# A change to a kernel

A Trainium2 kernel in raw Bass. Each change is traced through the code before it is run; then its result is given, and at the end why.

## The inputs

From the reference program:

~~~python
D_MODEL = 2048
BATCH = 1
SEQ = 512
DEPTH = 1
SB_HEADS = 8
SB_HEAD_DIM = 128
SB_WIDTH = SB_HEADS * SB_HEAD_DIM
SB_BLOCK = 128
HG_HEADS = 8
HG_KEY_DIM = 128
HG_VAL_DIM = 128
HG_K_WIDTH = HG_HEADS * HG_KEY_DIM
HG_V_WIDTH = HG_HEADS * HG_VAL_DIM
HG_CHUNK = 64
IN_COLS = 3 * SB_WIDTH + 2 * HG_K_WIDTH + 2 * HG_V_WIDTH + 2 * D_MODEL
D_FF = 5632
CONV_WIDTH = 3
EPS = 1e-6
kernel_name = "hybrid_stickbreaking_hgrn2_convffn"
_drawn_inputs = setup_inputs
def setup_inputs(seed: int = 0) -> dict:
    key = jax.random.key(seed)
    ks = jax.random.split(key, 16)
    f32 = jnp.float32
    nrm = lambda k, shape, s: jax.random.normal(k, shape, f32) * s
    return {
        "x": nrm(ks[0], (BATCH, SEQ, D_MODEL), 1.0),
        "g_mix": 1.0 + nrm(ks[1], (DEPTH, D_MODEL), 0.02),
        "w_in": nrm(ks[2], (DEPTH, D_MODEL, IN_COLS), D_MODEL ** -0.5),
        "g_q": 1.0 + nrm(ks[3], (DEPTH, SB_HEAD_DIM), 0.02),
        "g_k": 1.0 + nrm(ks[4], (DEPTH, SB_HEAD_DIM), 0.02),
        "lb_logits": nrm(ks[5], (DEPTH + 1, HG_K_WIDTH), 0.5),
        "g_hg_out": 1.0 + nrm(ks[6], (DEPTH, HG_VAL_DIM), 0.02),
        "p_a": nrm(ks[7], (DEPTH, SB_WIDTH, D_MODEL), SB_WIDTH ** -0.5),
        "p_b": nrm(ks[8], (DEPTH, HG_V_WIDTH, D_MODEL), HG_V_WIDTH ** -0.5),
        "w_o": nrm(ks[9], (DEPTH, D_MODEL, D_MODEL), D_MODEL ** -0.5),
        "g_ffn": 1.0 + nrm(ks[10], (DEPTH, D_MODEL), 0.02),
        "w_up": nrm(ks[11], (DEPTH, D_MODEL, 2 * D_FF), D_MODEL ** -0.5),
        "conv_w": nrm(ks[12], (DEPTH, CONV_WIDTH, 2 * D_FF), CONV_WIDTH ** -0.5),
        "conv_b": nrm(ks[13], (DEPTH, 2 * D_FF), 0.02),
        "w_down": nrm(ks[14], (DEPTH, D_FF, D_MODEL), D_FF ** -0.5),
    }
def setup_inputs(seed=0):
    import zlib
    import numpy as np
    out = dict(_drawn_inputs(seed))
    spreads = {}
    factors = {'g_mix': 4.102,
     'g_q': 28.393,
     'g_k': 26.674,
     'lb_logits': 2.908,
     'g_hg_out': 8.0,
     'g_ffn': 13.263,
     'conv_b': 13.085}
    for name, (base, spread) in spreads.items():
        noise = np.random.default_rng([zlib.crc32(name.encode()), seed]).standard_normal(out[name].shape)
        drawn = base * np.exp(spread * noise) if base else spread * noise
        out[name] = __import__('jax').numpy.asarray(drawn.astype(out[name].dtype))
    for name, factor in factors.items():
        out[name] = (out[name] * factor).astype(out[name].dtype)
    return out
~~~

## The kernel

This version passes the check below. Parts that the changes do not touch are left out, as marked.

~~~python
import numpy as np
import concourse.bass as bass
from concourse import mybir
F32 = mybir.dt.float32
F32R = mybir.dt.float32r
I32 = mybir.dt.int32
ALU = mybir.AluOpType
ACT = mybir.ActivationFunctionType
P = 128
SEQ = 512
DM = 2048
KT = DM // P
# ... lines 13 to 18 left out
UK = 8
UC = UK * P
WSLOTS = 4
LEAD = 2
NB = SEQ // P
SUB = [2, 8, 32]
# ... lines 25 to 33 left out
GROUP = 4
GATES = 2 * KT
GATE_TILES = 8
GATE_PAIRS = (GATES - GATE_TILES) // 2
PAIR_SLOTS = GATE_PAIRS * (KT // 2)
START_G = UNITS1
# ... lines 40 to 45 stand in the diff
KP = KT // 2
CYCLE = KP + GROUP
RING = 6
SC = 4 * P
WC = 7 * P
GROUPS_F = [[0, 1]] + [list(range(4 * g + 2, 4 * g + 6)) for g in range(10)] + [[FT - 2, FT - 1]]
# ... lines 52 to 56 left out
def feed_forward_slots():
# ... lines 58 to 62 left out
    for f in range(FT):
# ... lines 64 to 66 left out
        elif f >= 6:
# ... lines 68 to 81 left out
UPS = [sum(t[0] == "up" for t in TABLE[NPRE:n]) for n in range(SLOTS + 1)]
START_F = [TABLE.index(("up", f, 0)) for f in range(FT)]
assert [t[1] for t in TABLE[:NPRE]] == [f for f in range(3) for _ in range(KP)] and NPRE % RING == 0
assert SLOTS == 528
DOWNS = sorted((d, c) for t in TABLE if t[0] == "down" for c, d, _, _, last in t[1] if last)
assert END == min(part[1] for t in TABLE[START_F[-1] + CYCLE:] for part in t[1])
assert [d for d, c in DOWNS] == list(range((len(GROUPS_F) - 1) * KT + 8))
# ... lines 89 to 103 left out
P_MIX, P_FFN, P_CONV = 0, KT, 2 * KT
P_LB0 = P_CONV + 2 * FT * 4
P_LB1 = P_LB0 + HEADS
P_GQ = P_LB1 + HEADS
P_GK, P_GH = P_GQ + 1, P_GQ + 2
NPAR = P_GQ + 3
# ... lines 110 to 115 stand in the diff
    def did(self, ins):
        ins.then_inc(self.sem, 1)
        self.n += 1
    def wait(self, back=0):
        self.eng.wait_ge(self.sem, self.base + (self.n - back))
def build_program(nc, x_t, wstream, wgates, wslots, wfirst, params, out_t):
    gates_dram = nc.dram_tensor("gates_scratch", (KT, 2, P, SEQ), F32, kind="Internal").ap()
    sums_dram = nc.dram_tensor("sums_scratch", (NGATE + NPRE, P, WC), F32, kind="Internal").ap()
    base = (nc.sbuf_base + 63) // 64 * 64
    T = SEQ * 4
    def sb(name, cols, at, dt=F32):
        return nc.alloc_sbuf_tensor_at(name, [P, cols], dt, offset=base + at)
    w_raw = [sb(f"w_raw{j}", UC, 8 * UC * j) for j in range(WSLOTS)]
    w_lo = [sb(f"w_lo{j}", UC, 8 * UC * j, F32R) for j in range(WSLOTS)]
    w_hi = [sb(f"w_hi{j}", UC, 8 * UC * j + 4 * UC, F32R) for j in range(WSLOTS)]
    g_raw = [sb(f"g_raw{j}", WC, 4 * WC * j) for j in range(RAWS)]
    g_hi = [sb(f"g_hi{j}", WC, 4 * WC * (RAWS + 2 * j), F32R) for j in range(PLACES)]
    g_lo = [sb(f"g_lo{j}", WC, 4 * WC * (RAWS + 2 * j + 1), F32R) for j in range(PLACES)]
    assert 4 * WC * (RAWS + 2 * PLACES) <= 8 * WSLOTS * UC
    R1 = 12 * WSLOTS * UC
    R2 = R1 + 2 * KT * T
    R3 = R2 + KT * T
    R4 = R3 + KT * T
# ... lines 139 to 141 left out
    m_raw = sb("m_raw", KT * SEQ, R1 + KT * T)
    m_lo = sb("m_lo", KT * SEQ, R1 + KT * T, F32R)
    x_in = sb("x_in", KT * SEQ, R2)
    y_raw = sb("y_raw", KT * SEQ, R2)
    y_lo = sb("y_lo", KT * SEQ, R2, F32R)
    x_sq = sb("x_sq", KT * SEQ, R3)
    y_hi = sb("y_hi", KT * SEQ, R3, F32R)
    NZ = ROW[4]
    za = sb("za", NZ, R3)
    SP = NZ + 3 * P
# ... lines 152 to 155 left out
    assert 13 * P == SP and 4 * NZ + 8 * SP <= 12 * NZ + 4 * (SEQ + 2 * P)
    xl = sb("xl", len(SUB) * STAGE4, R3)
    assert len(SUB) * STAGE4 <= 3 * NZ
# ... lines 159 to 162 left out
    qn_hi, qn_lo = sb("qn_hi", SEQ, 32 * 1024, F32R), sb("qn_lo", SEQ, 32 * 1024 + T, F32R)
    kn_hi, kn_lo = (sb(n, 2 * P, 32 * 1024 + 2 * T + j * 8 * P, F32R) for j, n in enumerate(("kn_hi", "kn_lo")))
    assert 2 * T + 16 * P <= 8 * NP
    S = sb("S", NB * SEQ, at)
    cq = sb("cq", 6 * P, at + NB * T)
    kc = sb("kc", SEQ, at + NB * T + 4 * 6 * P)
    pre = sb("pre", SEQ, at + NB * T + 4 * 6 * P + T)
    suf = sb("suf", SEQ, at + NB * T + 4 * 6 * P + 2 * T)
    assert at + NB * T + 4 * 6 * P + 3 * T <= R4
    tile = [R4 + j * T for j in range(12)]
# ... lines 173 to 178 left out
    assert 8 * TOP + 8 * P <= 8 * 1024
    sq_lo = sb("sq_lo", SEQ, tile[4], F32R)
    sq_hi = sb("sq_hi", SEQ, 32 * 1024 + 8 * NP, F32R)
    t_at = [R3 + j * 4 * T for j in range(4)] + [32 * 1024, 40 * 1024, tile[0], tile[4]]
# ... lines 183 to 190 left out
    c0 = R4 + 12 * T
    lmask = sb("lmask", 64 + len(SUB) * VC4, c0)
    c1 = c0 + 4 * (64 + len(SUB) * VC4)
    ident = sb("ident", P, c1)
    ntri_r = sb("ntri_r", P, c1 + 4 * P, F32R)
    nones_r = sb("nones_r", P, c1 + 8 * P, F32R)
    mask = sb("mask", P, c1 + 12 * P)
    ones_r = sb("ones_r", P, c1 + 20 * P, F32R)
    c1 += 24 * P
    K = 1024
    ring_at = [0, 7 * K, 14 * K, 21 * K, R1 + 46 * K, R1 + 53 * K]
    w4_two = [sb(f"w4_two{j}", 4 * WC, ring_at[2 * j]) for j in range(RING // 2)]
    w4_raw = [w4_two[j // 2][:, 2 * WC * (j % 2):2 * WC * (j % 2) + WC] for j in range(RING)]
    w4_lo = [sb(f"w4_lo{j}", WC, a, F32R) for j, a in enumerate(ring_at)]
    w4_hi = [sb(f"w4_hi{j}", WC, a + 4 * WC, F32R) for j, a in enumerate(ring_at)]
    VC = 7 * HALF
    kp_at = [R2 + 8 * VC * j for j in range(4)] + [32 * K, R1, R1 + 32 * K, R1 + 14 * K]
    v_parts = [sb(f"v_parts{j}", 2 * VC, a, F32R) for j, a in enumerate(kp_at)]
    v_hi, v_lo = [t[:, 0:VC] for t in v_parts], [t[:, VC:2 * VC] for t in v_parts]
    assert 32 * K + 8 * VC + T <= R1 and kp_at[3] + 8 * VC + 4 * T <= R4 and R1 + 64 * K == R2
    vr_at = [R4 - 4 * T, R4 - 2 * T, tile[2]]
# ... lines 212 to 218 stand in the diff
    s_lo = [sb(f"s_lo{j}", SEQ, a + T, F32R) for j, a in enumerate(s_at)]
    PAD = 2
    a_pad = [sb("a_gate", SEQ + PAD, tile[8]), sb("a_val", SEQ + PAD, tile[8] + T + 32)]
    y_gate, y_val = sb("y_gate", SEQ, tile[10] + 64), sb("y_val", SEQ, tile[11] + 64)
    stage = [sb(f"stage{j}", SEQ, c0 + 64 + T * j) for j in range(STAGES)]
    assert c0 + 64 + STAGES * T <= c1
    stage_end = [sb(f"stage_end{j}", SEQ, R2 + T * j) for j in range(END_STAGES)]
    part_sum = sb("part_sum", LAST * SEQ, R2 + T * END_STAGES)
    last_out = sb("last_out", LAST * SEQ, R2 + T * (END_STAGES + LAST))
# ... lines 228 to 231 left out
    c0 = c1
    ones = sb("ones", P, c0)
    c0 += 4 * P
    par = sb("par", NPAR, c0)
    c0 = (c0 + 4 * NPAR + 31) // 32 * 32
    lb = sb("lb", 4 * HEADS, c0)
    c0 += 16 * HEADS
    gq_s = sb("gq_s", 1, c0)
    wait_cell = sb("wait_cell", 1, c0 + 32)
    first_cell = sb("first_cell", 1, c0 + 64)
    c0 += 96
    assert base + c0 <= nc.sbuf_usable_end
    ntri, nones, nmask = (sb(n, P, tile[j]) for j, n in enumerate(("ntri", "nones", "nmask")))
    banks = nc.alloc_psum_tensor("bank", [P, 8 * SEQ], F32)
    bank = [banks[:, j * SEQ:(j + 1) * SEQ] for j in range(8)]
    Z = bank[2:6]
    misc_a, misc_b = bank[6], bank[7]
# ... lines 249 to 255 stand in the diff
    par_mix_in, par_in = sem("par_mix_in"), sem("par_in")
    x_arrived = [sem(f"x_arrived{j}") for j in range(len(XS))]
    half_in = [sem(f"half_in{j}") for j in range(HALVED)]
    half_hi, half_ready = sem("half_hi"), sem("half_ready")
    const_step, const_ready = sem("const_step"), sem("const_ready")
    u_hi_ready, u_ready, x_sq_ready = sem("u_hi_ready"), sem("u_ready"), sem("x_sq_ready")
    sumsq_ready, rms_sum, rms_ms, rms_rs, rms_step = (
        sem(n) for n in ("sumsq_ready", "rms_sum", "rms_ms", "rms_rs", "rms_step"))
# ... lines 264 to 277 left out
    u_raw_ready, t_hi_ready, t_kp_ready = sem("u_raw_ready"), sem("t_hi_ready"), sem("t_kp_ready")
    gw_step, gw_sums, gate_step = sem("gw_step"), sem("gw_sums"), sem("gate_step")
    sums_step = [[sem(f"sums_step{j}_{lane}") for lane in range(LANES)] for j in range(4)]
    gate_stored = [sem(f"gate_stored{j}") for j in range(2)]
    y_hi_ready, y_ready = sem("y_hi_ready"), sem("y_ready")
# ... lines 283 to 304 left out
    def cols(t, j, n=SEQ):
        return t[:, bass.ds(j * n, n)] if not isinstance(j, int) else t[:, j * n:(j + 1) * n]
# ... lines 307 to 371 left out
    def gate_unit(k):
        return WSLOTS + START_P + KP * (k + 1)
# ... lines 374 to 383 left out
    def down_bank(d):
        if d >= END:
            return bank[2 + d % GROUP]
        return bank[(7, 0, 1, 7)[d % GROUP] if wide(d // GROUP + 2) else GROUP + d % GROUP]
    with nc.Block() as block:
        @block.sync
        def _(sp_):
            def load_unit(n, slot):
                sp_.dma_start(w_raw[slot][:, :], wstream[n, :, :]
                              if isinstance(n, int) else wstream[bass.ds(n, 1), :, :]
                              .rearrange("o p c -> (o p) c")).then_inc(w_in_slot[slot], 16)
            def load_slot(n, ring):
                sp_.dma_start(w4_raw[ring][:, 0:SC], wslots[n, :, :]
# ... lines 397 to 399 left out
            def load_half(n, half):
                here = slice(half * HC, (half + 1) * HC)
                sp_.dma_start(w_raw[n][:, here], wstream[n, :, here]).then_inc((half_in, w_in_slot)[half][n], 16)
            sp_.dma_start(par[:, 0:KT], params[:, 0:KT]).then_inc(par_mix_in, 16)
            load_half(0, 0)
            for e, (k0, k1) in enumerate(XS):
                sp_.dma_start(x_in[:, k0 * SEQ:k1 * SEQ], x_t[:, k0 * SEQ:k1 * SEQ]).then_inc(x_arrived[e], 16)
# ... lines 407 to 412 left out
                if k1 == UK:
                    load_half(2, 0)
                if k1 == UK + 2:
                    load_half(2, 1)
            sp_.dma_start(par[:, KT:NPAR], params[:, KT:NPAR]).then_inc(par_in, 16)
            load_unit(3, 3)
            with sp_.Fori(1, START_P // WSLOTS) as r:
                for slot in range(WSLOTS):
                    sp_.wait_ge(unit_done, r * WSLOTS + (slot + 1))
                    load_unit(r * WSLOTS + slot, slot)
# ... lines 423 to 433 stand in the diff
                    sp_.dma_start(g_raw[raw][:, 0:SC], wgates[j // 2, :, :]).then_inc(g_raw_in[raw], 16)
            for slot in range(WSLOTS):
                if slot == 0:
                    sp_.wait_ge(w_ready, START2 - 1)
                else:
                    sp_.wait_ge(w_ready, START2)
                    sp_.wait_ge(unit_done, START2 + slot + 1)
                load_unit(START_P + slot, slot)
            with sp_.Fori(START2 // WSLOTS + 1, START4 // WSLOTS) as r:
                for slot in range(WSLOTS):
                    sp_.wait_ge(unit_done, r * WSLOTS + (slot + 1))
                    load_unit(r * WSLOTS + (slot - PAIR_SLOTS), slot)
            for lane in range(LANES):
                sp_.wait_ge(sums_step[3][lane], 16 * ((NGATE + NPRE) // LANES))
            for n in range(NPRE):
                if n < RING:
                    sp_.wait_ge(unit_done, WSLOTS + START4 - WSLOTS + min(n, WSLOTS - 1) + 1)
                else:
                    sp_.wait_ge(slot_done, n - RING + 1)
                sp_.dma_start(w4_raw[n % RING][:, :], sums_dram[NGATE + n, :, :]).then_inc(w4_in[n % RING], 16)
            with sp_.Fori(NPRE // RING, SLOTS // RING) as r:
                for ring in range(RING):
                    sp_.wait_ge(slot_done, r * RING + (ring + 1 - RING))
# ... lines 457 to 459 left out
            for e in range(d + 1 - STAGES, d + 1):
                _, done, value = stage_of(e)
                sp_.wait_ge(done, value)
            sp_.wait_ge(slot_done, SLOTS - RING)
            sp_.dma_start(part_sum[:, :], out_t[:, c * SEQ:]).then_inc(part_sum_in, 16)
            sp_.wait_ge(last_ready, 1)
            sp_.dma_start(out_t[:, c * SEQ:(c + 1) * SEQ], last_out[:, 0:SEQ]).then_inc(last_stored, 16)
            for half in range(2):
                at_ = SEQ + HALF * half
                sp_.wait_ge(last_ready, 2 + half)
                sp_.dma_start(out_t[:, c * SEQ + at_:c * SEQ + at_ + HALF],
                              last_out[:, at_:at_ + HALF]).then_inc(last_stored, 16)
            sp_.wait_ge(last_stored, 16 * 3)
        @block.gpsimd
        def _(pool):
# ... lines 475 to 520 left out
            for turn in range(batches + 3):
                if turn < HEADS:
                    pool.wait_ge(unit_done, WSLOTS + turn * HEAD_UNITS + 10)
# ... lines 524 to 531 left out
            for g in range(GATES):
                if g == GATES - 2:
                    for j in range(2):
                        pool.wait_ge(gate_stored[j], 16 * 2)
                    pool.wait_ge(unit_done, gate_unit(GATE_PAIRS - 1) - 1)
# ... lines 537 to 549 left out
            with pool.Fori(0, KT // 2 - 1) as r:
                for j in range(2):
                    pool.wait_ge(tile_out, r * 2 + (2 + TILES3 + j + 1))
                    pool.dma_start(cols(out_t, r * 2 + j), hb[j][:, :]).then_inc(h_stored[j], 16)
                    pool.dma_start(xr[j][:, :], cols(x_t, r * 2 + (j + 2))).then_inc(xr_in[j], 16)
            for j in range(2):
                c = KT - 2 + j
                pool.wait_ge(tile_out, 2 + TILES3 + c + 1)
                pool.dma_start(cols(out_t, c), hb[j][:, :]).then_inc(h_stored[j], 16)
# ... lines 559 to 562 left out
            for d, c in DOWNS[:-LAST]:
                buf, done, _ = stage_of(d)
                pool.wait_ge(down_out, GROUP + d + 1)
# ... lines 566 to 575 left out
        def _(act):
            steps = Steps(act, act_step)
            def split_hi(n, slot, arrived):
                act.wait_ge(w_in_slot[slot], arrived)
                act.wait_ge(unit_done, n + 1)
                act.activation(w_hi[slot][:, :], w_raw[slot][:, :], ACT.Copy).then_inc(w_hi_ready, 1)
            def split_ahead(start, i, body, p):
                q = p + LEAD
                before = PAIR_SLOTS if start >= START_P else 0
# ... lines 585 to 595 left out
            def first_hi(n, half):
                here = slice(half * HC, (half + 1) * HC)
                act.wait_ge((half_in, w_in_slot)[half][n], 16)
                act.activation(w_hi[n][:, here], w_raw[n][:, here],
                               ACT.Copy).then_inc((half_hi, w_hi_ready)[half], 1)
# ... lines 601 to 638 left out
            def squares_of(x):
                steps.did(act.activation(sq[:, :], x, ACT.Square))
                steps.wait()
                act.activation(sq_hi[:, :], sq[:, :], ACT.Copy).then_inc(sq_hi_ready, 1)
            def head_steps(i, hh, p):
# ... lines 644 to 652 left out
                def values(k):
                    act.wait_ge(vt_done, per(2, k))
                    act.activation(v_tok[:, :], misc_b[:, :], ACT.Copy)
                    act.activation(v_hi2[:, :], misc_b[:, 0:2 * P], ACT.Copy).then_inc(vt_ready, 1)
# ... lines 657 to 668 left out
                if p == (8 if late else 4):
                    inv_sqrt_start(ms_ready, nth("k"), rs_ready)
                    if per(1, 0) >= ROUNDED:
                        act.wait_ge(qk_ready, per(2, 1))
                        act.activation(qn_hi[:, :], qn[:, :], ACT.Copy).then_inc(prod_hi_ready, 1)
                if late and p == 9:
                    values(1)
                if p == 6 + 3 * late:
                    if per(1, 0) >= ROUNDED:
                        act.wait_ge(qk_ready, per(2, 2))
                        act.activation(kn_hi[:, :], kn[:, 0:2 * P], ACT.Copy).then_inc(prod_hi_ready, 1)
# ... lines 680 to 687 left out
                if p == 7 + 3 * late:
                    act.wait_ge(sp_ready, per(1, 1))
                    act.wait_ge(later_ready, per(1, 1))
                    act.activation(sp_hi[:, :], sp[:, :], ACT.Copy).then_inc(sp_hi_ready, 1)
# ... lines 692 to 704 left out
                if p == 12 + late:
                    act.wait_ge(mix_done, per(2, 1))
                    act.activation(cols(y_raw, per(1, 0)), misc_a[:, :], ACT.Copy).then_inc(act_step, 1)
                    steps.n += 1
                if p == 12 + late:
                    values(2)
                    act.wait_ge(prod_ready, per(2, 2))
                    act.activation(prod_hi[:, :], prod[:, :], ACT.Copy).then_inc(prod_hi_ready, 1)
# ... lines 713 to 716 left out
                if p == 16 + late:
                    act.wait_ge(lev_done, per(2, 2))
                    act.activation(S[:, P:SEQ], Z[2][:, 0:3 * P], ACT.Copy)
                    act.activation(S[:, SEQ + 2 * P:2 * SEQ], Z[3][:, 0:2 * P], ACT.Copy)
                    act.activation(S[:, 2 * SEQ + 3 * P:3 * SEQ], Z[3][:, 2 * P:3 * P],
                                   ACT.Copy).then_inc(cross_ready, 1)
                if p == 18 + late:
                    act.wait_ge(sel_ready, per(2, 2))
                    for b in range(2):
                        ins = act.activation(S_hi[:, ROW[b]:ROW[b + 1]], S[:, b * SEQ + b * P:(b + 1) * SEQ],
                                             ACT.Copy)
                    ins.then_inc(S_hi_ready, 1)
                if p == 19 + late:
                    act.wait_ge(mix_done, per(2, 2))
                    act.activation(cols(y_raw, per(1, HEADS)), misc_b[:, :], ACT.Copy)
# ... lines 732 to 741 left out
                        if early and p in (2, 4):
                            split_ahead(0, i, BODY1, hh * HEAD_UNITS + p + 1)
                        if not i == hh == 0:
                            head_steps(i, hh - 1, HEAD_UNITS + p)
                        head_steps(i, hh, p)
            for i in range(HEADS // HEADS_PER_BODY):
# ... lines 748 to 758 stand in the diff
            def gate_copy(k):
                act.wait_ge(gate_step, GATE_STEPS * k)
                for c, b in enumerate(gate_banks(k)):
                    if c < 6:
                        act.wait_ge(early_done, 6 * k + c + 1)
                    else:
                        act.wait_ge(unit_done, gate_unit(k))
                    act.activation(g_parts.rearrange("p (a x) -> p a x", a=2)[:, :, 2 * c * SEQ + HALF:2 * c * SEQ + SEQ],
                                   bank[b].rearrange("p (a c) -> p a c", a=2), ACT.Copy).then_inc(p1_ready, 1)
            def high_sums(kp):
                act.wait_ge(t_ready, kp + 1)
                act.activation(t_hi[kp][:, :], t_raw[:, :], ACT.Copy).then_inc(t_hi_ready, 1)
            YC = GROUP * SEQ
            def y_high(c):
# ... lines 773 to 776 left out
                act.wait_ge(unit_done, gate_unit(GATE_PAIRS - 2) + c + 1)
                act.activation(y_hi[:, c * YC:(c + 1) * YC], y_raw[:, c * YC:(c + 1) * YC],
                               ACT.Copy).then_inc(y_hi_ready, 1)
# ... lines 780 to 789 left out
            for j in range(PAIR_SLOTS):
# ... lines 791 to 794 left out
                else:
                    if j + 2 == PAIR_SLOTS:
                        act.wait_ge(w_ready, START2)
                    split_ahead(START_P, 0, 0, j)
# ... lines 799 to 806 left out
            with act.Fori(0, KT // 2) as i:
                for c in range(2):
                    for p in range(2):
                        split_ahead(START2, i, 2 * 2, 2 * c + p)
# ... lines 811 to 813 left out
                        if p == 1:
                            act.wait_ge(m_raw_ready, i * 2 + (c + 1))
                            act.activation(cols(m_hi, i * 2 + c), cols(m_raw, i * 2 + c),
                                           ACT.Copy).then_inc(m_hi_ready, 1)
            def tile3(c):
# ... lines 819 to 823 left out
                act.activation(v_raw[i % 3][:, at_:at_ + SEQ], hb[c % 2][:, :], ACT.Copy,
                               scale=col(par, P_FFN + c)).then_inc(v_raw_ready, 1)
                act.activation(sq[:, :], hb[c % 2][:, :], ACT.Square).then_inc(h_sq_ready, 1)
            def hi_kp(i):
                act.wait_ge(t_ready, KP + i + 1)
                act.activation(v_hi[i][:, 0:3 * HALF], v_raw[i % 3][:, 0:3 * HALF], ACT.Copy)
                act.activation(v_hi[i][:, 3 * HALF:VC], t_raw[:, :], ACT.Copy).then_inc(v_hi_ready, 1)
            def hi_slot(n):
                if exists(n):
# ... lines 833 to 837 left out
                    width = WC if is_up(n) else SC
                    act.activation(w4_hi[ring][:, 0:width], w4_raw[ring][:, 0:width], ACT.Copy).then_inc(w4_hi_ready, 1)
# ... lines 840 to 848 left out
            act.wait_ge(unit_done, WSLOTS + START4 - 2)
# ... lines 850 to 855 left out
            def p1_copy(n, f):
# ... lines 857 to 860 left out
                elif f > 0:
                    act.wait_ge(up_out, 1)
                b0 = 4 * (f == 1)
                act.activation(g_sum[:, 0:HALF], bank[b0][:, 0:HALF], ACT.Copy).then_inc(p1_ready, 1)
            def low_halves(f, late):
                if late:
                    act.wait_ge(slot_done, START_F[f] + KP)
                    act.wait_ge(s_raw_ready, f)
                    act.activation(part_list(late_sum, 4), bank_halves(EARLY, 7, 1),
                                   ACT.Copy).then_inc(low_copied, 1)
                else:
                    act.wait_ge(early_done, 6 * WIDE_PAIRS + f - WIDE + 1)
                    act.wait_ge(up_out, f - 1)
                    act.activation(part_list(early_sum, EARLY), bank_halves(0, EARLY, 1),
                                   ACT.Copy).then_inc(low_copied, 1)
# ... lines 876 to 888 left out
            def s_high(n, f):
                act.wait_ge(s_raw_ready, (f + 1))
                act.activation(s_hi[f % 8][:, :], s_raw[f % 8][:, :], ACT.Copy).then_inc(s_hi_ready, 1)
            def take_down(n, d, slots_done):
# ... lines 893 to 897 left out
                act.activation(stage_of(d)[0][:, :], down_bank(d)[:, :], ACT.Copy).then_inc(down_out, 1)
            act.sem_inc(down_out, GROUP)
            def position(n):
# ... lines 901 to 913 left out
                if at_ == 1:
                    act.wait_ge(sumsq_ready, 2)
                    act.activation(h_sq_hi[:, :], og[:, :], ACT.Copy).then_inc(x_sq_ready, 1)
                if at_ == 2:
                    act.wait_ge(unit_done, WSLOTS + START4)
# ... lines 919 to 983 left out
        def _(dve):
            steps = Steps(dve, dve_step)
            def split_lo(n, slot):
                dve.wait_ge(w_hi_ready, n + 1)
                dve.tensor_tensor(w_lo[slot][:, :], w_raw[slot][:, :], w_hi[slot][:, :].bitcast(F32),
                                  ALU.subtract).then_inc(w_ready, 1)
# ... lines 990 to 1000 left out
            def first_lo(n, half):
                here = slice(half * HC, (half + 1) * HC)
                dve.wait_ge((half_hi, w_hi_ready)[half], n + 1)
                dve.tensor_tensor(w_lo[n][:, here], w_raw[n][:, here], w_hi[n][:, here].bitcast(F32),
                                  ALU.subtract).then_inc((half_ready, w_ready)[half], 1)
# ... lines 1006 to 1149 left out
            def head_steps(i, hh, p, taken=False):
                def per(a, b):
                    return i * (HEADS_PER_BODY * a) + (hh * a + b)
                def take(t, out):
                    dve.wait_ge(unit_done, per(HEAD_UNITS, WSLOTS + (4 if late and t < 2 else 2 * t + 2)))
                    b = t if late and t < 4 else (hh * HEAD_TILES + t) % 2
                    dve.tensor_tensor(out, bank[b][:, :], r_tok[:, :], ALU.mult).then_inc(tile_out, 1)
# ... lines 1157 to 1303 left out
                if p == 23:
                    yb = cols(y_raw, per(1, HEADS))
# ... lines 1306 to 1309 left out
            def take_first(i, hh):
                t = hh * HEAD_TILES
                steps.wait()
                dve.wait_ge(unit_done, i * BODY1 + hh * HEAD_UNITS + WSLOTS + 2)
                dve.tensor_tensor(qn[:, :], bank[t % 2][:, :], r_tok[:, :], ALU.mult).then_inc(tile_out, 1)
# ... lines 1315 to 1340 left out
            def gate_tile(t):
# ... lines 1342 to 1344 left out
                dve.wait_ge(unit_done, WSLOTS + START_G + 2 * t + 2)
                dve.tensor_tensor(g_out[j][:, :], bank[t % 2][:, :], r_tok[:, :], ALU.mult).then_inc(tile_out, 1)
# ... lines 1347 to 1354 left out
            def u_sums(kp):
                u = u_raw[kp]
                dve.wait_ge(u_raw_ready, kp + 1)
                dve.wait_ge(t_kp_ready, kp)
                dve.tensor_tensor(part(t_raw, 0), part(u, 1), part(u, 0), ALU.subtract).then_inc(t_step, 1)
                dve.tensor_tensor(part(t_raw, 1), part(u, 3), part(u, 1), ALU.subtract)
                dve.wait_ge(t_step, 2 * kp + 1)
                dve.tensor_tensor(part(t_raw, 2), part(u, 3), part(t_raw, 0), ALU.subtract).then_inc(t_step, 1)
                dve.wait_ge(t_step, 2 * kp + 2)
                dve.tensor_tensor(part(t_raw, 3), part(u, 2), part(t_raw, 2), ALU.subtract).then_inc(t_ready, 1)
            def low_sums(kp):
                dve.wait_ge(t_hi_ready, kp + 1)
# ... lines 1367 to 1374 stand in the diff
                                  ALU.add).then_inc(gw_step, 1)
                dve.wait_ge(gw_step, u * 2 + 1)
                dve.tensor_tensor(blocks(w, S2), blocks(w, S1), blocks(w, A11), ALU.add).then_inc(gw_step, 1)
                dve.wait_ge(gw_step, u * 2 + 2)
# ... lines 1379 to 1385 stand in the diff
                stores = 16 * ((GATE_TILES + 2 * k) // 2)
                if q == 0:
                    dve.wait_ge(p1_ready, gate_copies(k) + 1)
                    dve.tensor_tensor(gu_sum[:, :], bank[b[0]][:, HALF:SEQ], gg_sum[:, 0:HALF],
                                      ALU.subtract).then_inc(gate_step, 1)
                    dve.wait_ge(gate_step, done + 1)
                    dve.tensor_tensor(gv_sum[:, :], gu_sum[:, :], bank[b[3]][:, 0:HALF],
                                      ALU.subtract).then_inc(gate_step, 1)
                    dve.scalar_tensor_tensor(out=gg_sum[:, HALF:SEQ], in0=bank[b[2]][:, HALF:SEQ], scalar=-1.0,
                                             in1=gu_sum[:, :], op0=ALU.mult, op1=ALU.subtract).then_inc(gate_step, 1)
                if q == 1:
                    dve.wait_ge(gate_stored[1], stores)
                    dve.wait_ge(gate_step, done + 2)
                    dve.tensor_tensor(g_out[1][:, :].rearrange("p (a c) -> p a c", a=2),
                                      gv_sum[:, :].unsqueeze(1).broadcast_to((P, 2, HALF)),
                                      bank[b[2]][:, :].rearrange("p (a c) -> p a c", a=2), ALU.add).then_inc(gate_step, 1)
                if q == 2:
                    dve.wait_ge(gate_stored[0], stores)
                    dve.wait_ge(gate_step, done + 3)
                    dve.tensor_tensor(g_out[0][:, :], bank[b[1]][:, :], gg_sum[:, :], ALU.add).then_inc(gate_step, 1)
# ... lines 1406 to 1441 left out
            YC = GROUP * SEQ
            def y_low(c):
                dve.wait_ge(y_hi_ready, c + 1)
                dve.tensor_tensor(y_lo[:, c * YC:(c + 1) * YC], y_raw[:, c * YC:(c + 1) * YC],
                                  y_hi[:, c * YC:(c + 1) * YC].bitcast(F32), ALU.subtract).then_inc(y_ready, 1)
# ... lines 1447 to 1464 left out
            for j in range(PAIR_SLOTS):
# ... lines 1466 to 1477 left out
                else:
                    split_lo(START_P + j + 2, (j + 2) % WSLOTS)
# ... lines 1480 to 1498 left out
            def two_branches(i):
                for c in range(2):
                    for p in range(2):
                        split_ahead(START2, i, 2 * 2, 2 * c + p)
# ... lines 1503 to 1508 left out
                        dve.wait_ge(unit_done, i * 4 + (WSLOTS + START2 + 2 * c + p + 1))
                        dve.tensor_tensor((tmp, og)[p][:, :], bank[BANKS2[2 * c + p]][:, :], g,
                                          ALU.mult).then_inc(tile_out, 1)
                        if p == 1:
                            mr = cols(m_raw, i * 2 + c)
# ... lines 1514 to 1525 left out
            def tile3(c):
# ... lines 1527 to 1531 left out
                dve.wait_ge(unit_done, WSLOTS + done)
                dve.tensor_tensor(hb[j][:, :], bank[BANKS3[j]][:, :], xr[j][:, :], ALU.add).then_inc(tile_out, 1)
# ... lines 1534 to 1646 left out
            def take_up(n, f):
# ... lines 1648 to 1653 left out
                dve.tensor_tensor(a_pad[1][:, PAD:PAD + SEQ].rearrange("p (a c) -> p a c", a=2),
                                  v_sum[:, :].unsqueeze(1).broadcast_to((P, 2, HALF)),
                                  bank[b0 + 2][:, :].rearrange("p (a c) -> p a c", a=2), ALU.add).then_inc(dve4_step, 1)
# ... lines 1657 to 1800 left out
        def _(pe):
            pe.sem_inc(unit_done, WSLOTS)
# ... lines 1803 to 1808 left out
            def unit(n, slot, b, hi, lo, k0, first, last, ready=None, step=None, middle=None, at_=UK // 2):
                pe.wait_ge(w_ready, n + 1)
                for kk in range(UK):
                    if middle is not None and kk == at_:
                        middle()
                    if ready is not None and kk % step == 0:
                        pe.wait_ge(ready, (k0 + kk) // step + 1)
                    ins = three(bank[b][:, :], slot, kk, cols(hi, k0 + kk), cols(lo, k0 + kk),
                                first and kk == 0, last and kk == UK - 1)
                ins.then_inc(unit_done, 1)
            def first_products(n, kk0, kk1):
                b, k0, first, last = n % 2, UK * (n // 2), n < 2, n >= 2
                for kk in range(kk0, kk1):
                    half, k = kk // (UK // 2), k0 + kk
                    wh, wl = w_hi[n][:, kk * P:(kk + 1) * P], w_lo[n][:, kk * P:(kk + 1) * P]
                    pe.wait_ge((half_hi, w_hi_ready)[half], n + 1)
                    pe.wait_ge(u_hi_ready, k + 1)
                    nc.tensor.matmul(bank[b][:, :], wh, cols(u_hi, k), start=first and kk == 0, stop=False)
                    pe.wait_ge((half_ready, w_ready)[half], n + 1)
# ... lines 1828 to 1831 left out
                if kk1 == UK:
                    ins.then_inc(unit_done, 1)
# ... lines 1834 to 1960 left out
            def phase1_body(i):
                for hh in range(HEADS_PER_BODY):
                    late = i == hh == 0
                    for p in range(HEAD_UNITS):
# ... lines 1965 to 1967 left out
                        if late and p == 0:
                            for kk0, kk1 in ((0, 2), (2, 4), (4, UK)):
                                for n in range(2):
                                    first_products(n, kk0, kk1)
                        elif late and p == 2:
                            first_products(2, 0, UK)
                        elif late and p == 3:
                            unit(3, 3, 1, u_hi, u_lo, UK, False, True)
                        elif not (late and p == 1):
                            unit(i * BODY1 + (hh * HEAD_UNITS + p), (hh * HEAD_UNITS + p) % WSLOTS,
                                 t if late and t < 4 else (hh * HEAD_TILES + t) % 2,
                                 u_hi, u_lo, UK * half, half == 0, half == 1,
                                 middle=MIDDLE.get(p) if late else None, at_=6 if p == 5 else UK // 2)
# ... lines 1981 to 1986 left out
            for u in range(2 * GATE_TILES):
# ... lines 1988 to 1990 left out
                unit(START_G + u, u % WSLOTS, t % 2, u_hi, u_lo, UK * half, half == 0, half == 1)
                head_steps(HEADS // HEADS_PER_BODY, -1, HEAD_UNITS + u)
            def gate_slot(j):
                k, kp = divmod(j, KP)
                n = START_P + j
                b = gate_banks(k)
                pe.wait_ge(w_ready, n + 1)
                even, odd = 2 * kp * SEQ, (2 * kp + 1) * SEQ
                for w, x, i, half in PRODUCTS:
                    if kp == 0 and half == 0:
                        pe.wait_ge(p1_ready, gate_copies(k - 1) + i)
                    out = bank[b[i]][:, half * HALF:(half + 1) * HALF]
                    wh, wl = (blocks(t[j % PLACES], w) for t in (g_hi, g_lo))
# ... lines 2004 to 2011 left out
                ins.then_inc(unit_done, 1)
# ... lines 2013 to 2018 left out
            def gate_highs(j, i0, i1):
                k, kp = divmod(j, KP)
                for i in range(i0, i1):
# ... lines 2022 to 2028 left out
                    ins = nc.tensor.matmul(bank[gate_banks(k)[i]].rearrange("p (a c) -> p a c", a=2),
                                           blocks(g_hi[j % PLACES], w), gate_moving(kp, x), start=kp == 0,
# ... lines 2031 to 2034 left out
            def gate_lows(j, i0, i1):
                k, kp = divmod(j, KP)
                for i in range(i0, i1):
                    w, x = WIDE_PRODUCTS[i]
                    ins = nc.tensor.matmul(bank[gate_banks(k)[i]][:, 0:HALF], blocks(g_lo[j % PLACES], w),
                                           gate_moving(kp, x)[:, 0, :], start=False, stop=False, skip_group_check=True)
                return ins
            def gate_wide(j):
                k, kp = divmod(j, KP)
                n = START_P + j
                if j == 0:
                    pe.wait_ge(ms_ready, 3 * HEADS)
                if k == 0:
                    pe.wait_ge(t_kp_ready, kp + 1)
                pe.wait_ge(w_hi_ready, n + 1)
                if kp == 0:
                    gate_highs(j, 0, SPLIT)
                    pe.wait_ge(w_ready, n + 1)
# ... lines 2053 to 2055 left out
                elif kp == KP - 1:
                    pe.wait_ge(w_ready, n + 1)
# ... lines 2058 to 2061 left out
                elif kp % 2 == 0:
                    gate_highs(j, 0, 7)
                    pe.wait_ge(w_ready, n + 1)
                    ins = gate_lows(j, 0, 7)
                else:
                    pe.wait_ge(w_ready, n + 1)
# ... lines 2068 to 2080 stand in the diff
                    pe.wait_ge(tile_out, i * 4 + (TILES2 + p - 1))
                    unit(i * 4 + (START2 + p), p, BANKS2[p], y_hi, y_lo, UK * (p % 2), True, True)
            def unit3(i, p, c, half):
                if half == 0:
                    pe.wait_ge(tile_out, i * 2 + (TILES3 + c + 1))
                pe.wait_ge(m_ready, UK * (half + 1))
                unit(i * 4 + (START3 + p), p, BANKS3[c], m_hi, m_lo, UK * half, half == 0, half == 1)
# ... lines 2088 to 2092 left out
            def bank_free(f, j):
                d = GROUP * (f - 3)
                if f == WIDE:
                    if j >= GROUP:
                        pe.wait_ge(down_out, GROUP + d + j - GROUP + 1)
                    return
                pe.wait_ge(drained, 2 * (f - WIDE) - (j < EARLY))
                if j < 2:
                    pe.wait_ge(down_out, GROUP + d + j + 2)
            def wide_high(f, kp, ring, j):
# ... lines 2103 to 2106 left out
                return nc.tensor.matmul(bank[j].rearrange("p (a c) -> p a c", a=2), w4_hi[ring][:, w * P:(w + 1) * P],
                                        both, start=kp == 0, stop=kp == KP - 1, skip_group_check=True)
            def wide_low(kp, ring, j):
                w, x = WIDE_PRODUCTS[j]
                return nc.tensor.matmul(bank[j][:, 0:HALF], w4_lo[ring][:, w * P:(w + 1) * P], part(v_hi[kp], x),
# ... lines 2112 to 2128 left out
            def down_free(d):
                f, i = d // GROUP + 2, d % GROUP
                if not wide(f):
                    pe.wait_ge(down_out, d + 1)
                elif d >= END + GROUP:
                    pe.wait_ge(down_out, d + 1)
                elif d >= END:
                    pe.wait_ge(drained, 2 * (FT - WIDE))
                elif i == 0:
                    pe.wait_ge(down_out, GROUP + d)
                elif i == 3:
                    pe.wait_ge(down_out, GROUP + d - 2)
                else:
                    pe.wait_ge(drained, 2 * (f - WIDE) + 1)
            def up_slot(n):
# ... lines 2144 to 2156 left out
                for w, x, b, half in PRODUCTS:
                    out = bank[4 * (f == 1) + b][:, half * HALF:(half + 1) * HALF]
# ... lines 2159 to 2164 left out
            def in_halves(ring, at_, fs, first):
                for half in range(2):
                    here = slice(HALF * half, HALF * (half + 1))
                    out = bank[half][:, 0:HALF]
                    for kk, f in enumerate(fs, at_):
                        wh, wl = (t[ring][:, kk * P:(kk + 1) * P] for t in (w4_hi, w4_lo))
# ... lines 2171 to 2177 left out
            def down_slot(n):
                at_, ring, loads = place(n)
                kk = 0
                pe.wait_ge(first_out, 1)
                pe.wait_ge(w4_hi_ready, at_ + 1)
                for c, d, fs, first, last in entry(n)[1]:
                    pe.wait_ge(s_ready, fs[-1] + 1)
                    down_free(d)
                    if d == DOWNS[-1][0]:
                        pe.wait_ge(w4_ready, at_ + 1)
                        ins = in_halves(ring, kk, fs, first)
                        continue
                    out = down_bank(d)[:, :]
                    for k, f in enumerate(fs, kk):
# ... lines 2192 to 2195 left out
                    for k, f in enumerate(fs, kk):
                        ins = nc.tensor.matmul(out, w4_lo[ring][:, k * P:(k + 1) * P], s_hi[f % 8][:, :],
                                               start=False, stop=last and f == fs[-1])
                    kk += len(fs)
                ins.then_inc(slot_done, 1)
            def slot4(n):
# ... lines 2202 to 2205 left out
                if n == 4:
# ... lines 2207 to 2209 left out
                    nc.tensor.matmul(bank[7][:, :], ones_r[:, :], h_sq_lo[:, :], start=False, stop=True).then_inc(rms_sum, 1)
# ... lines 2211 to 2282 left out
~~~

## The check

Each version is built for the chip and then run in the instruction-level simulator with its race detector on. The run must end, and the outputs must be finite and agree with the reference within bounds. A version can fail by a data race, a semaphore race, a deadlock, NaN or inf, wrong values, a read of memory that it has not written, or a refusal by the build. The simulator fills memory that was never written with NaN and refuses most reads of bytes that still belong to an earlier tile. The race detector takes semaphore waits and drains, with what follows from them, as order. Queue order serves between TensorE's matmuls and transposes, except in the row-tile case below; on another engine it does not order a compute instruction's write after an earlier compute instruction's read, whatever the distance. It also counts as data races, when nothing orders them, two engines on one PSUM bank and 32-partition quadrant, reads included; two matmuls from different row tiles of one tiling mode into one bank and quadrant; and two Pool instructions in which different Q7 cores both read or both write the same 16 partitions, the cores being counted from each operand's start partition. A wait on an engine's compute instruction covers its earlier compute instructions. Most reads of SBUF or PSUM bytes last written under another tensor's name are refused, padding included.

## Change 1, to the kernel above

~~~diff
--- before.py
+++ after.py
@@ -40,6 +40,7 @@
 START_P = START_G + 2 * GATE_TILES
 START2 = START_P + PAIR_SLOTS
 RAWS, PLACES = 3, 3
+FOURTH = 9
 START3 = START2 + UNITS2
 START4 = START3 + UNITS3
 HALF = SEQ // 2
@@ -110,6 +111,10 @@
 EXP_LN_SET, SIGMOID_SET = 6, 2
 SUMSQ = [{2: "q", 4: "k", 21: "out"}, {6: "q", 7: "k", 21: "out"}]
 T_UNITS = [5, 6, 8, 10, 11, 12, 14]
+def raw_place(j):
+    return j % RAWS if j < FOURTH else (j - FOURTH - 1) % (RAWS + 1)
+def raw_loads(j):
+    return sum(raw_place(i) == raw_place(j) for i in range(j + 1))
 class Steps:
     def __init__(self, eng, sem):
         self.eng, self.sem, self.base, self.n = eng, sem, 0, 0
@@ -212,7 +217,8 @@
     v_raw = [sb(f"v_raw{j}", 2 * SEQ, a) for j, a in enumerate(vr_at)]
     t_raw = sb("t_raw", 4 * HALF, c0)
     gu_sum, gv_sum, gg_sum = sb("gu_sum", HALF, c0), sb("gv_sum", HALF, c0 + T // 2), sb("gg_sum", SEQ, c0 + T)
-    assert c0 + 2 * T <= c1
+    g_raw.append(sb(f"g_raw{RAWS}", WC, c0))
+    assert c0 + 2 * T <= c1 and 4 * WC <= 2 * T
     s_at = [R1 + 28 * K, R1 + 60 * K, R4 - 4 * T, R4 - 2 * T] + [R4 + 2 * T * j for j in range(4)]
     s_hi = [sb(f"s_hi{j}", SEQ, a, F32R) for j, a in enumerate(s_at)]
     s_raw = [sb(f"s_raw{j}", SEQ, a + T) for j, a in enumerate(s_at)]
@@ -249,7 +255,7 @@
     BANKS2, BANKS3 = [4, 5, 6, 7], [6, 7]
     sem = nc.alloc_semaphore
     w_in_slot = [sem(f"w_in_slot{j}") for j in range(WSLOTS)]
-    g_raw_in = [sem(f"g_raw_in{j}") for j in range(RAWS)]
+    g_raw_in = [sem(f"g_raw_in{j}") for j in range(RAWS + 1)]
     w_hi_ready, w_ready = sem("w_hi_ready"), sem("w_ready")
     unit_done = sem("unit_done")
     tile_out = sem("tile_out")
@@ -423,11 +429,14 @@
             for lane in range(LANES):
                 sp_.wait_ge(sums_step[3][lane], 16 * (NGATE // LANES))
             for j in range(PAIR_SLOTS):
-                raw = j % RAWS
-                if j < RAWS:
+                raw = raw_place(j)
+                if j == FOURTH:
+                    sp_.wait_ge(t_kp_ready, KP)
+                elif j < RAWS:
                     sp_.wait_ge(unit_done, WSLOTS + START_P - (3, 3, 2)[j])
                 else:
-                    sp_.wait_ge(w_ready, START_P + j - RAWS + 1)
+                    before = j - RAWS - (j > FOURTH)
+                    sp_.wait_ge(w_ready, START_P + before + 1)
                 if j % 2 == 0:
                     sp_.dma_start(g_raw[raw][:, :], sums_dram[j // 2, :, :]).then_inc(g_raw_in[raw], 16)
                 else:
@@ -748,11 +757,11 @@
                 phase1_body(i)
             def gate_hi(j):
                 if j % 2 == 0:
-                    act.wait_ge(g_raw_in[j % RAWS], 16 * (j // RAWS + 1))
+                    act.wait_ge(g_raw_in[raw_place(j)], 16 * raw_loads(j))
                 else:
                     act.wait_ge(gw_sums, j // 2 + 1)
                 act.wait_ge(unit_done, WSLOTS + START_P + ((-1, 0, 0)[j] if j < PLACES else j - PLACES + 1))
-                act.activation(g_hi[j % PLACES][:, :], g_raw[j % RAWS][:, :], ACT.Copy).then_inc(w_hi_ready, 1)
+                act.activation(g_hi[j % PLACES][:, :], g_raw[raw_place(j)][:, :], ACT.Copy).then_inc(w_hi_ready, 1)
             def gate_p1(k):
                 act.wait_ge(unit_done, gate_unit(k))
                 act.activation(gg_sum[:, 0:HALF], bank[gate_banks(k)[0]][:, 0:HALF], ACT.Copy).then_inc(p1_ready, 1)
@@ -1367,8 +1376,8 @@
                 dve.tensor_tensor(t_lo[kp][:, :], t_raw[:, :], t_hi[kp][:, :].bitcast(F32),
                                   ALU.subtract).then_inc(t_kp_ready, 1)
             def gate_sums(j):
-                w, u = g_raw[j % RAWS], j // 2
-                dve.wait_ge(g_raw_in[j % RAWS], 16 * (j // RAWS + 1))
+                w, u = g_raw[raw_place(j)], j // 2
+                dve.wait_ge(g_raw_in[raw_place(j)], 16 * raw_loads(j))
                 dve.tensor_tensor(blocks(w, S1, 2).rearrange("p (a c) -> p a c", a=2),
                                   blocks(w, 0).unsqueeze(1).broadcast_to((P, 2, P)),
                                   blocks(w, A22, 2).rearrange("p (a c) -> p a c", a=2),
@@ -1379,7 +1388,7 @@
                 dve.tensor_tensor(blocks(w, S4), blocks(w, A12), blocks(w, S2), ALU.add).then_inc(gw_sums, 1)
             def gate_lo(j):
                 dve.wait_ge(w_hi_ready, START_P + j + 1)
-                dve.tensor_tensor(g_lo[j % PLACES][:, :], g_raw[j % RAWS][:, :],
+                dve.tensor_tensor(g_lo[j % PLACES][:, :], g_raw[raw_place(j)][:, :],
                                   g_hi[j % PLACES][:, :].bitcast(F32), ALU.subtract).then_inc(w_ready, 1)
             def gate_pair(k, q):
                 b, done = gate_banks(k), GATE_STEPS * k
@@ -2068,13 +2077,31 @@
                     gate_lows(j, 0, 7)
                     ins = gate_highs(j, 0, 7)
                 return ins
+            def first_y_unit(p):
+                out = bank[BANKS2[p]][:, :]
+                block = lambda t, kk: t[p][:, kk * P:(kk + 1) * P]
+                pe.wait_ge(w_hi_ready, START2 + p + 1)
+                for kk in range(UK):
+                    if kk % GROUP == 0:
+                        pe.wait_ge(y_hi_ready, (UK * p + kk) // GROUP + 1)
+                    nc.tensor.matmul(out, block(w_hi, kk), cols(y_hi, UK * p + kk), start=kk == 0, stop=False)
+                for kk in range(UK):
+                    if kk % GROUP == 0:
+                        pe.wait_ge(y_ready, (UK * p + kk) // GROUP + 1)
+                    nc.tensor.matmul(out, block(w_hi, kk), cols(y_lo, UK * p + kk), start=False, stop=False)
+                pe.wait_ge(w_ready, START2 + p + 1)
+                for kk in range(UK):
+                    ins = nc.tensor.matmul(out, block(w_lo, kk), cols(y_hi, UK * p + kk), start=False, stop=kk == UK - 1)
+                ins.then_inc(unit_done, 1)
             for j in range(PAIR_SLOTS):
                 if j // KP < WIDE_PAIRS:
                     gate_wide(j).then_inc(unit_done, 1)
                 else:
                     gate_slot(j)
             pe.wait_ge(tile_out, 2 + TILES2 - 2)
-            for p in range(4):
+            for p in range(2):
+                first_y_unit(p)
+            for p in range(2, 4):
                 unit(START2 + p, p, BANKS2[p], y_hi, y_lo, UK * (p % 2), True, True, y_ready, GROUP)
             with pe.Fori(1, KT // 2) as i:
                 for p in range(4):
~~~

### Trace

1. Hunks in the diff's order.
- `FOURTH = 9` is a new constant.
- `raw_place` and `raw_loads` map a gate slot j to a raw buffer and to a count of loads.
- `g_raw.append(sb("g_raw3", WC, c0))` adds a fourth raw buffer over `t_raw`, `gu_sum`, `gv_sum` and `gg_sum`.
- `g_raw_in` gets a fourth semaphore.
- The sync queue's gate loads use the new places and waits.
- `gate_hi`, `gate_sums` and `gate_lo` index by `raw_place`, and the first two count by `raw_loads`.
- `first_y_unit` replaces `unit` for the first two units at START2, on banks 4 and 5.

2. Places by hand. PAIR_SLOTS = 12 * 8 = 96.
- For j = 0..8 the place is j % 3.
- j = 9 gives (-1) % 4 = 3; j = 10, 11, 12, 13 give 0, 1, 2, 3.
- j = 50 gives 40 % 4 = 0.
- The last four are 92 -> 2, 93 -> 3, 94 -> 0, 95 -> 85 % 4 = 1.
- In the old code 93, 94, 95 sat in 0, 1, 2, so the final occupants have moved.

3. Does each load wait for the previous occupant of its buffer? The wait is `w_ready >= START_P + before + 1`, with before = j - 3 below 9 and j - 4 above. For j = 10 before is 6, the last holder of place 0. For 11 it is 7, for 12 it is 8, for 13 it is 9, and for 95 it is 91 (81 % 4 = 1). Each names the right holder. `gate_lo(before)` reads the buffer after `w_hi_ready` reports `gate_hi`, which for odd slots waits for `gate_sums`, so all these readers are covered.

4. Do the arrival counts agree? `raw_loads(10)` counts 0, 3, 6, 10, so 64, and `raw_loads(9)` is 1, so 16. Only one load per place is in flight, since the next waits for a consumer that had seen the full count. The Trainium skill's DMA page says that only the full 16 means all data has landed, and each value used is a full multiple.

5. Fourth buffer, first use. WC * 4 = 3584 bytes from c0, over `t_raw` (4096 bytes). The load at j = 9 waits `t_kp_ready >= KP`, that is 8. `low_sums` increments it after reading `t_raw`, having waited for `t_hi_ready`, which covers ACT's read. Place 3 only gets j = 9, 13, ..., 93, all odd: the DMA writes SC = 512 columns and `gate_sums` fills the rest under the same name before `gate_hi`. That closes the name question. Whether the Vector queue places any work on slot 9 ahead of `low_sums(7)` lies in omitted lines, so no deadlock can be shown.

6. Fourth buffer against `gg_sum`, `gu_sum` and `gv_sum`. `gate_p1(k)` waits `unit_done >= gate_unit(k)`. For k = 11 all 96 slots are done, and each slot waited for its `w_ready`, so `gate_lo(93)` is past. For smaller k the answer depends on WIDE_PAIRS and the wide sums, which are left out.

7. Who takes over the raw buffers after the gate phase? The unchanged sync lines are

`if slot == 0: sp_.wait_ge(w_ready, START2 - 1)` followed by `load_unit(START_P + slot, slot)`.

The DMA writes `w_raw[0][:, :]`, UC = 1024 columns, bytes 0 to 4095 of the base. The raw buffers sit at 4 * WC * j: `g_raw0` 0..3583, `g_raw1` 3584..7167, `g_raw2` 7168..10751. The load therefore covers all of `g_raw0` and bytes 3584..4095 of `g_raw1`, which are its columns 0..127.

8. What does that wait prove? START2 - 1 = START_P + 95, so `gate_lo(94)` has finished and `gate_lo(95)` need not have. Before the change slot 95 lay in `g_raw2` at 7168, beyond 4095, so leaving out one gate was sound. Now `raw_place(95)` = 1, and slot 95 occupies `g_raw1`. Its readers are `gate_sums(95)`, `gate_hi(95)` with `g_raw[raw_place(j)][:, :]`, and `gate_lo(95)`, and all touch columns 0..127.

9. Could another wait order them? `gate_hi(95)` waits `unit_done >= WSLOTS + START_P + 93`, while `gate_hi(94)` needs only 92, so one more PE slot separates them. `gate_lo(95)` waits `w_hi_ready >= START_P + 96`, and its own increment brings `w_ready` to START2. The slot 0 load asks for one less. Slots 1 to 3 wait `w_ready >= START2`, but they are issued after the slot 0 load. On the sync queue the previous instruction is the load of j = 95, which waited only for `gate_lo(91)`. Nothing printed on that queue puts `gate_lo(95)` before the DMA into `w_raw[0]`. ACT's `act.wait_ge(w_ready, START2)` guards ACT's later splits, not the DMA.

10. The consequence: a DMA write to bytes 3584..4095 is unordered with ACT's read in `gate_hi(95)` and the Vector engine's read in `gate_lo(95)`. If the DMA lands early, those reads also meet bytes of another name; if late, the values survive, but the accesses are still unordered.

11. `first_y_unit`, briefly.
- p = 0 waits `y_hi_ready` 1, 2 and p = 1 waits 3, 4; `y_ready` goes the same way. These match the chunk counts of `y_high` and `y_low`.
- `w_hi_ready >= START2 + p + 1` covers the high part, and `w_ready` guards `w_lo`, which overlays `w_raw`.
- Start is on the first matmul and stop on the last. Each unit has its own bank, and TensorE writes land in issue order per the Trainium skill's PSUM page.
- Before the loop stands `pe.wait_ge(tile_out, 2 + TILES2 - 2)`, as before.
- One `unit_done` is sent per unit, so the later counts hold. These units close.

12. Weighing. The rotation within the gate phase is counted correctly, and the new TensorE units are sound as far as printed. The hand-over is not: slot 95 moved to a buffer that the early `w_raw[0]` load overlaps by 512 bytes, while the wait still stops at `gate_lo(94)`. That missing order holds on every schedule. A read under the wrong name is possible only with certain timing, and the hidden gate sums are open. The forecast is a data race between the sync DMA into `w_raw[0]` and the reads of `g_raw1` for slot 95.

Verdict before the run: it fails with a data race (chance of passing: 4 in 100).

### Result

The version failed with a data race.

~~~text
RaceCondition: Single-core race (core 0)
WRITE(w_raw0_49) without proper synchronization with prior op READ(g_raw1_62) which is DVE instruction #1613, but this WRITE is only synchronized with DVE instructions through #1612. The current op is SDMA packets on HWDGE queue of SP (qSPDynamicHW) engines 0,1,2,3,4,5,6,7,8,9,10,11,12,13,14,15 (#239 on engine 0).
Prior Instruction I-9157 : DVE TensorTensor wait:S[g_raw_in1]>=400 out=[dt.float32@g_raw1_62_set+512:[[896, 128], [1, 256]]] in=[dt.float32@g_raw1_62_set:[[896, 128], [0, 2], [1, 128]], dt.float32@g_raw1_62_set+256:[[896, 128], [1, 256]]] op=AluOpType.add  update:S[gw_step]++1
Current Instruction I-490 :  SP DMACopy wait:S[w_ready]>=223 out=[dt.float32@w_raw0_49_set:[[1024, 128], [1, 1024]]] in=[dt.float32@wstream_set+16777216:[[1024, 128], [1, 1024]]] queue=qSPDynamicHW mode=Copy oob_is_err=True cce_op=AluOpType.bypass single_packet=False ant_dge_precooked=True  update:S[w_in_slot0]+=16
~~~

## Trying a fix

Steps 7 to 9 found this. The current op waits `w_ready` 223 = START2 - 1; prior DVE #1613, waiting `g_raw_in1` at 400 = 16 * 25, is the first add of `gate_sums(95)`. The load must wait for START2, hence `gate_lo(95)`.

~~~diff
--- before.py
+++ after.py
@@ -444,5 +444,5 @@
             for slot in range(WSLOTS):
                 if slot == 0:
-                    sp_.wait_ge(w_ready, START2 - 1)
+                    sp_.wait_ge(w_ready, START2)
                 else:
                     sp_.wait_ge(w_ready, START2)
~~~

At 224, `gate_lo(95)` is done; it follows `gate_sums(95)` on the Vector queue and `gate_hi(95)` through `w_hi_ready`, so every printed reader of `g_raw1` precedes the DMA. Slot 95 does not need the delayed load, so no cycle appears; slots 1 to 3 already wait for START2. No count or space changes. The remaining risk is a hidden second fault, likeliest where `g_raw3` shares bytes with the gate sums in left-out lines. Chance of passing: 90 in 100.

The patched version passed the check.

The run confirms the cause and the cure; the patched version was not run on a chip. `START2` supplies exactly the missing gate, `gate_lo(95)`, and leaves the fourth buffer and `first_y_unit` whole. Given up is the overlap of the slot 0 load with the last gate's reads. Another cure: slot 95 moved to `g_raw2` or `g_raw3`, which lie beyond byte 4095, would let the old wait stand, provided that the load of slot 95 then waits for that buffer's last holder, 92 or 93. The forecast's doubt about `g_raw3` rested on left-out lines.

## Why change 1 failed

A count one short of the total is sound only while the last slot lies outside the bytes that the load overwrites, or while something else orders that slot's accesses before the load. In the kernel before the change slot 95 lay in place 95 % 3 = 2, at byte 7168, which protected the wait left unchanged; the new `raw_place` took that away.

The values on a chip could be wrong: no printed wait puts the reads of slot 95 before the load, and the skill's architecture page calls unsynchronised access a real hazard. Corruption depends on timing; not run.

The trace in hindsight. Steps 7 to 9 decided it, and they hold. Step 8 listed `gate_sums(95)` among the readers, and its first add is the read reported; step 10 named only `gate_hi(95)` and `gate_lo(95)`. Steps 5 and 6 left doubts that rest on left-out lines, the Vector order around `low_sums` and the wide sums. The patched version keeps `FOURTH = 9` and the fourth buffer, so its pass shows no deadlock and no reported race there, though the left-out lines remain unseen.

To carry over. When a change alters a buffer rotation, recompute which buffer each of the last slots occupies and compare it with the hand-over waits left unchanged, especially one set a count short because the last slot used to lie outside the overlap.
